# A change to a kernel

A Trainium2 kernel in raw Bass. Each change is traced through the code before it is run; then its result is given, and at the end why.

## The inputs

From the reference program:

~~~python
D_MODEL = 2048
BATCH = 1
SEQ = 256
DEPTH = 1
N_HEADS = 8
HEAD_DIM = 128
ATTN_W = N_HEADS * HEAD_DIM
MOBA_BLOCK = 256
MOBA_TOPK = 3
MOBA_QCHUNK = 64
N_BUCKETS = 32
MAX_DISTANCE = 128
LRU_W = D_MODEL // 2
LRU_BLOCKS = 8
LRU_BW = LRU_W // LRU_BLOCKS
LRU_CONV = 4
LRU_C = 8.0
SC_W = D_MODEL // 2
SC_CONV = 3
D_FF = 4 * D_MODEL
N_BRANCH = 3
EPS = 1e-6
IN_SPLITS = (ATTN_W, ATTN_W, ATTN_W, LRU_W, LRU_W, SC_W, SC_W, SC_W, N_BRANCH * D_MODEL)
N_IN = sum(IN_SPLITS)
SSD_WIDTH = D_MODEL // 2
SSD_HEAD_DIM = 64
SSD_HEADS = SSD_WIDTH // SSD_HEAD_DIM
SSD_GROUPS = 2
SSD_STATE = 128
SSD_CONV = 4
SSD_CHUNK = 128
ATT_WIDTH = D_MODEL - SSD_WIDTH
ATT_HEAD_DIM = 128
ATT_HEADS = ATT_WIDTH // ATT_HEAD_DIM
ATT_KV_HEADS = 4
IDX_HEADS = 16
IDX_HEAD_DIM = 64
IDX_TOPK_MAX = 256
Q_BLOCK = 128
D_FF_2 = 4 * D_MODEL
MIX_WIDTH = SSD_WIDTH + ATT_WIDTH
DT_COL_SCALE = 0.1
N_Z = SSD_WIDTH
N_BC = SSD_GROUPS * SSD_STATE
CONV_CH = SSD_WIDTH + 2 * N_BC
N_DT = SSD_HEADS
def setup_inputs(seed=0):
    out = dict(first_inputs(seed))
    for name, value in second_inputs(seed + 1).items():
        if name != "x":
            out[name + "_2"] = value
    return out
def setup_inputs(seed=0):
    import zlib
    import numpy as np
    out = dict(_drawn_inputs(seed))
    spreads = {}
    factors = {'gate_b': 6.342,
     'rel_table': 3.851,
     'lru_ba': 8.0,
     'lru_bx': 8.0,
     'conv_b_2': 6.881,
     'g_ssd_2': 4.582,
     'g_q_2': 8.0,
     'g_k_2': 8.0,
     'g_kidx_2': 5.306,
     'g_mlp_2': 3.439}
    for name, (base, spread) in spreads.items():
        noise = np.random.default_rng([zlib.crc32(name.encode()), seed]).standard_normal(out[name].shape)
        drawn = base * np.exp(spread * noise) if base else spread * noise
        out[name] = __import__('jax').numpy.asarray(drawn.astype(out[name].dtype))
    for name, factor in factors.items():
        out[name] = (out[name] * factor).astype(out[name].dtype)
    return out
~~~

## The kernel

This version passes the check below. Parts that the changes do not touch are left out, as marked.

~~~python
from contextlib import ExitStack
import numpy as np
import concourse.bass as bass
from concourse import mybir
F32 = mybir.dt.float32
F32R = mybir.dt.float32r
I32 = mybir.dt.int32
ALU = mybir.AluOpType
ACT = mybir.ActivationFunctionType
AX_X = mybir.AxisListType.X
ds = bass.ds
P = 128
T = 256
D = 2048
DT = D // P
KC = 8
CW = KC * P
NSLOT = 4
LEAD = 4
HEADS = 8
FF_GROUPS = 4
EPS = 1e-6
NEG = -1e30
TAKEN = -3e38
QK_SCALE = float(P) ** -0.5
RSQRT_SCALE = 6.2e18
GELU_C0 = 0.7978845608028654
GELU_C1 = GELU_C0 * 0.044715
L1_UNITS = 7
L1_CHUNKS = 16 + 8 * 2 * L1_UNITS
Y_CHUNKS = 16 * 9
OUT_CHUNKS = 32
MLP_CHUNKS = FF_GROUPS * 64
L2_CHUNKS = 90
L2_EVACS = 4 + 8 + 8
B_Y = L1_CHUNKS
B_OUT1 = B_Y + Y_CHUNKS
B_MLP1 = B_OUT1 + OUT_CHUNKS
B_L2 = B_MLP1 + MLP_CHUNKS
B_OUT2 = B_L2 + L2_CHUNKS
B_MLP2 = B_OUT2 + OUT_CHUNKS
CHUNKS = B_MLP2 + MLP_CHUNKS
# ... lines 43 to 49 stand in the diff
G_OUT1 = G_Y + 24
G_MLP1 = G_OUT1 + NG
G_K = G_MLP1 + FF_GROUPS * NG
G_V = G_K + 1
G_OUT2 = G_V + 1
G_MLP2 = G_OUT2 + 3 * NG
GATE_ORDER = (0, 2, 1)
PARAMS = {}
_at = 0
for _name, _n in [
    ("g_mix1", 16), ("gate_b", 48), ("lru_w", 32), ("lru_b", 8), ("lru_ba", 8), ("lru_bx", 8), ("lam", 8),
    ("sc_w", 24), ("g_mlp1", 16), ("final_g", 16), ("g_mix2", 16), ("conv_w", 48), ("conv_b", 12),
    ("g_mlp2", 16), ("g_ssd", 8), ("d_skip", 8), ("g_q", 1), ("g_k", 1), ("g_kidx", 1), ("dt_bias", 16),
    ("a_log", 16),
]:
    PARAMS[_name] = _at
    _at += _n
N_PARAMS = _at
DT_ROW = 96
WI_COL = 64
BLOCK_GROUPS = [(0, 0), (0, 1), (0, 2), (1, 0), (1, 1), (1, 2), (1, 3)]
# ... lines 71 to 78 stand in the diff
for _l, _g in BLOCK_GROUPS:
    for _q in range(2 if (_l, _g) in SECOND_GROUPS else 1):
        BLOCK_PHASES.append((_l, _g, _q))
        for _j in BLOCK_STEPS[_q]:
# ... lines 83 to 88 stand in the diff
        self.base, self.terms = base, terms
    def plus(self, k):
        return At(self.base + k, *self.terms)
    def times(self, k):
        return At(self.base * k, *[(i, s * k) for i, s in self.terms])
    def value(self, k=0):
        v = self.base + k
        for i, step in self.terms:
            v = i * step + v
        return v
    def mod(self, n):
        assert all(s % n == 0 for _, s in self.terms)
        return self.base % n
    def div(self, n):
        assert all(s % n == 0 for _, s in self.terms)
        return At(self.base // n, *[(i, s // n) for i, s in self.terms])
    def least(self):
        return self.base
class Steps:
    def __init__(self, eng, sem, per, rnd):
        self.eng, self.sem, self.per, self.rnd, self.k = eng, sem, per, rnd, 0
    def step(self, ins):
        ins.then_inc(self.sem, 1)
        self.k += 1
        assert self.k <= self.per
    def wait(self, k=None, eng=None):
        (eng or self.eng).wait_ge(self.sem, self.rnd.times(self.per).value(self.k if k is None else k))
class Semaphores:
    def __init__(self, make):
        self.par_landed = make("par_landed")
        self.cst_landed = make("cst_landed")
        self.oh_landed = make("oh_landed")
        self.tab_landed = make("tab_landed")
        self.pads = make("pads")
# ... lines 123 to 128 stand in the diff
        self.fg_landed = make("fg_landed")
        self.rt_ready = make("rt_ready")
        self.rt_copied = make("rt_copied")
        self.t_half = make("t_half")
        self.t_evac = make("t_evac")
        self.turned = make("turned")
        self.ssq_done = make("ssq_done")
        self.x2_done = make("x2_done")
        self.rr_ready = make("rr_ready")
        self.rb_ready = make("rb_ready")
        self.up_copied = make("up_copied")
        self.l1_copied = make("l1_copied")
        self.l1_summed = make("l1_summed")
        self.setup_act = make("setup_act")
        self.setup_dve = make("setup_dve")
        self.sp_dve = make("sp_dve")
        self.sp_act = make("sp_act")
        self.bias_ps = make("bias_ps")
        self.bias_copied = make("bias_copied")
        self.bias_out = make("bias_out")
        self.causal_landed = make("causal_landed")
        self.bias_in = make("bias_in")
# ... lines 151 to 238 left out
def program(nc, x, x_rows, stream, gates, gateb, finalb, params, consts, onehot, table, bias_scratch, out):
    with ExitStack() as ctx:
        top = nc.sbuf_top
        base = (nc.sbuf_base + 63) // 64 * 64
        place = [base]
        def sb(name, words, dt=F32, at=None):
            off = place[0] if at is None else at
            t = nc.alloc_sbuf_tensor_at(name, [P, words], dt, offset=off)
            if at is None:
                place[0] = off + (4 * words + 31) // 32 * 32
                assert place[0] <= top, (name, place[0], top)
            return t[:, :], off
        def psum(name):
            return ctx.enter_context(nc.psum_tensor(name, [P, 512], F32))[:, :]
        raw = sb("raw", NSLOT * CW)[0].rearrange("p (s c) -> p s c", s=NSLOT)
        whi = sb("whi", NSLOT * CW, F32R)[0].rearrange("p (s c) -> p s c", s=NSLOT)
        wlo = sb("wlo", NSLOT * CW, F32R)[0].rearrange("p (s c) -> p s c", s=NSLOT)
        X = sb("X", 2 * D)[0].rearrange("p (h c) -> p h c", h=2)
        a_w = sb("a_w", DT * 2 * T, F32R)[0].rearrange("p (m w) -> p m w", w=2 * T)
        a_hi, a_lo = a_w[:, :, 0:T], a_w[:, :, T:2 * T]
        b_f, at_b = sb("b_w", DT * 2 * T, F32R)
        b_w = b_f.rearrange("p (m w) -> p m w", w=2 * T)
        b_hi, b_lo = b_w[:, :, 0:T], b_w[:, :, T:2 * T]
        br_f, at_br = sb("branches", 12288, F32R)
        br_w = br_f.rearrange("p (r m w) -> p r m w", r=3, w=2 * T)
        br = [[br_w[:, r, :, T * h:T * h + T] for h in range(2)] for r in range(3)]
        def under(start, words):
            place2 = [start]
            def take(name, n):
                t = sb(name, n, F32, at=place2[0])[0]
                place2[0] += (4 * n + 31) // 32 * 32
                assert place2[0] <= start + 4 * words, name
                return t
            return take
        par = sb("par", N_PARAMS)[0]
        cst = sb("cst", 384)[0]
        ident, ones = cst[:, 0:128], cst[:, 128:256]
        tril = cst[:, 256:384]
        par2 = sb("par2", 96)[0]
        m4sp, ba2, bx2 = par2[:, 0:8], par2[:, 8:16], par2[:, 16:24]
        nlam, gb2 = par2[:, 24:32], par2[:, 32:80]
        convh = sb("convh", 60)[0]
        rB = sb("rB", T)[0]
        rn_f, at_rn = sb("rn", 3 * T)
        rn = rn_f.rearrange("p (k t) -> p k t", t=T)
        half = sb("half", 2 * T)[0].rearrange("p (k t) -> p k t", t=T)
        sq = sb("sq", 2 * T)[0].rearrange("p (k t) -> p k t", t=T)
        t1 = sb("t1", T)[0]
        t2 = sb("t2", T)[0]
        L = sb("L", 384)[0]
        PTs = sb("PTs", 384)[0]
        small = sb("small", 8)[0]
        nmx, den, rden = small[:, 0:2], small[:, 2:4], small[:, 4:6]
        wk_f, at_wk = sb("wk", 9 * T)
        wk = wk_f.rearrange("p (k t) -> p k t", t=T)
        tsm = sb("tsm", 48)[0]
        ssq = tsm[:, 0:16].rearrange("p (s h n) -> p s h n", s=2, h=2)
        ss = tsm[:, 16:20].rearrange("p (s h) -> p s h", s=2)
        tv, ty, tw = tsm[:, 20:22], tsm[:, 22:24], tsm[:, 24:26]
        rT, r1T, r2T, rrT, rsq = tsm[:, 26:28], tsm[:, 28:30], tsm[:, 30:32], tsm[:, 32:34], tsm[:, 34:36]
        take = under(at_b, 8192)
        l1 = [HeadTiles(take, k) for k in range(2)]
        l1_c = take("l1_c", T)
        l1_v = take("l1_v", 8 * T).rearrange("p (h c) -> p h c", h=2)
        U = take("bias", HEADS * T).rearrange("p (h t) -> p h t", t=T)
        wg = take("wg", 2 * T).rearrange("p (h t) -> p h t", t=T)
        gth_f, at_gth = sb("gth", 6 * T)
        gth = gth_f.rearrange("p (k t) -> p k t", t=T)
        take = under(at_rn, 9 * T)
        gate = [[take(f"gate{k}{h}", COLS) for h in range(2)] for k in range(2)]
        take = under(at_wk, 9 * T)
        mixt = [take(f"mixt{h}", COLS) for h in range(2)]
        ytmp = take("ytmp", COLS)
        take = under(at_gth, 4 * T)
        gbias = [take(f"gbias{k}", COLS) for k in range(2)]
        W = gth_f.rearrange("p (k e c) -> p k e c", k=2, e=2)
        take = under(at_rn, 9 * T)
        em = take("em", 2 * T)
        zr = take("zr", 2 * T).rearrange("p (k t) -> p k t", t=T)
        zt = take("zt", T)
        take("square", 2 * T)
# ... lines 320 to 334 left out
        zg_f = sb("zg", DT * 2 * T, F32, at=at_b)[0].rearrange("p (m w) -> p m w", w=2 * T)
# ... lines 336 to 370 left out
        rg = take("rg", 8)[:, 0:4].rearrange("p (g h) -> p g h", h=2)
        sums = sb("sums", 3 * COLS, F32, at=at_br)[0]
        sums_hi = sb("sums_hi", 6 * COLS, F32R, at=at_br + 12 * COLS)[0].rearrange("p (k c) -> p k c", k=2)
        sums_lo = sb("sums_lo", 6 * COLS, F32R, at=at_br + 36 * COLS)[0].rearrange("p (k c) -> p k c", k=2)
        mixed_hi = sb("mixed_hi", N_BLOCK * COLS, F32R, at=at_br + 60 * COLS)[0].rearrange("p (k c) -> p k c", c=COLS)
        mixed_lo = sb("mixed_lo", 4 * COLS, F32R, at=at_br + (60 + 4 * N_BLOCK) * COLS)[0].rearrange("p (k c) -> p k c", c=COLS)
        mixed_lo = [mixed_lo[:, k, :] for k in range(4)]
        take = under(at_gth, 6 * T)
        even, mixed = take("even", T), take("mixed", COLS)
        take = under(at_wk, 9 * T)
        parts = [[take(f"part{n}", COLS) for n in range(4)]]
        take = under(at_rn, 5 * T)
        parts.append([take("part4", COLS), take("part5", COLS), sb("part6", COLS, F32, at=at_gth + 12 * T)[0],
                      sb("part7", COLS, F32, at=at_br + 92 * COLS)[0]])
        acc = [psum("acc0"), psum("acc1")]
        pS, pT, pV, pO, pG, pN = (psum(n) for n in ("pS", "pT", "pV", "pO", "pG", "pN"))
        turn = pair_first = (pV, pN)
        def tbanks(i, down=False):
            return (pS, pT) if i.mod(2) else (pO, pG) if down else (acc[0], acc[1])
        s = Semaphores(lambda name: ctx.enter_context(nc.semaphore(name)))
        x_landed = [ctx.enter_context(nc.semaphore(f"x_landed{k}")) for k in range(8)]
        landed = [ctx.enter_context(nc.semaphore(f"landed{k}")) for k in range(NSLOT)]
# ... lines 393 to 398 stand in the diff
            return par[:, ds(k.value(o), 1)] if isinstance(k, At) else par[:, o + k:o + k + 1]
        def block_group(layer, g):
            return BLOCK_GROUPS.index((layer, g)) if (layer, g) in BLOCK_GROUPS else None
        def phase(layer, g, q):
            return BLOCK_PHASES.index((layer, g, q)) if (layer, g, q) in BLOCK_PHASES else None
        def block_tile(p, m):
            return m.base % 2 if p is not None and not m.terms and m.base < 2 * N_BLOCK else None
        def apart(eng):
            eng.nop(nofuse=True)
        def tile(buf, m):
            return buf[:, ds(m.value(), 1), :].rearrange("p a t -> p (a t)")
        def unit_bank(u):
            return acc[(u + 1) % 2]
        def unit_end(u):
            return 2 * u + 9 + (8 if u > 8 else 0)
        block = ctx.enter_context(nc.Block())
        @block.sync
        def _(sp):
            def load(c, slot):
                sp.dma_start(raw[:, slot, :], stream[ds(c, 1)].rearrange("a p c -> (a p) c")).then_inc(landed[slot], 16)
            sp.dma_start(par, params).then_inc(s.par_landed, 16)
            load(0, 0)
            for c in range(1, NSLOT):
# ... lines 422 to 427 left out
            whole = CHUNKS // NSLOT
            with sp.Fori(1, whole) as i:
                for k in range(NSLOT):
                    sp.wait_ge(s.lo_done, i * NSLOT + (k - NSLOT + 1))
                    load(i * NSLOT + k, k)
            for c in range(whole * NSLOT, CHUNKS):
                sp.wait_ge(s.lo_done, c - NSLOT + 1)
                load(c, c % NSLOT)
        @block.gpsimd
        def _(pool):
            for k in range(2):
                nc.gpsimd.memset(l1[k].xr[:, 0:3], 0.0)
                nc.gpsimd.memset(l1[k].cx[:, 0:2], 0.0)
            nc.gpsimd.memset(L, 0.0).then_inc(s.pads, 1)
            for n in range(NG):
                pool.wait_ge(s.lo_done, 5 + 2 * n)
                pool.dma_start(X[:, :, COLS * n:COLS * n + COLS], x_rows[:, :, COLS * n:COLS * n + COLS])\
                    .then_inc(xtok_landed[n], 16)
            pool.wait_ge(s.bias_copied, 1)
            rows = bias_scratch.rearrange("h (p r c) -> (h p) r c", p=16, r=8)
            for k in range(8):
                pool.dma_start(rows[:, k, :], brow).then_inc(s.bias_out, 16)
            pool.wait_ge(s.bias_out, 16 * 8)
            for h in range(HEADS):
                pool.dma_start(U[:, h, :], bias_scratch[h, 128:128 + P * 511].rearrange("(p c) -> p c", c=511)[:, 0:T])\
                    .then_inc(s.bias_in, 16)
            for k in range(2):
                pool.dma_start(wg[:, k, :], gates[:, T * k:T * k + T]).then_inc(wg_landed[k], 16)
            with pool.Fori(1, 4) as i:
                for k in range(2):
                    pool.wait_ge(s.lru_pe, i * 2 + (k - 1))
                    pool.dma_start(wg[:, k, :], gates[:, ds(i * (2 * T) + T * k, T)]).then_inc(wg_landed[k], 16)
            for q in range(4):
                for n, g in enumerate(GATE_ORDER):
# ... lines 462 to 467 stand in the diff
            nc.gpsimd.memset(kibd, 0.0)
            nc.gpsimd.memset(score, 0.0)
            pool.wait_ge(s.mix_ready, 8)
            for k in range(2):
                last = nc.gpsimd.memset(cb[k], 0.0)
            last.then_inc(s.cleared, 1)
            pool.wait_ge(s.bias_in, 16 * HEADS)
            pool.wait_ge(s.crow_ready, 1)
            flat = bias_scratch[0, 0:16 * T]
            pool.dma_start(flat.rearrange("(n t) -> n t", t=T), crow[0:16, :]).then_inc(s.crow_out, 16)
            pool.wait_ge(s.crow_out, 16)
            pool.wait_ge(s.scores_ready, 16)
            for m in range(8):
                if m >= 4:
# ... lines 482 to 487 stand in the diff
            def prep(c):
                c = c.plus(LEAD)
                if c.least() >= CHUNKS:
                    return
                slot = c.mod(NSLOT)
                act.wait_ge(landed[slot], c.div(NSLOT).times(16).value(16))
                if c.least() >= NSLOT:
                    act.wait_ge(s.mm_done, c.value(1 - NSLOT))
# ... lines 496 to 501 stand in the diff
                        act.wait_ge(s.block_done, k - 1)
                    A(sums_hi[:, k % 2, :], sums, ACT.Copy).then_inc(s.sums_hi, 1)
            def norm_in(m, gain):
                A(a_hi[:, m, :], xF[:, m, :], ACT.Copy, scale=pcol(gain, m)).then_inc(s.a_hi_ready, 1)
            def square_x(i, n, base, part=0, ready=None):
                for h in range(2):
                    before = base + (4 if base == 16 else 2) * n + 2 * part + h
                    if before:
                        act.wait_ge(s.ssq_done, before)
                    if i is not None:
                        act.wait_ge(s.t_evac if ready is None else ready, (2 * i if ready is None else 2 * n) + h + 1)
                    A(sq.rearrange("p k t -> p (k t)"), X[:, h, COLS * n:COLS * n + COLS], ACT.Square,
                      accum_out=ssq[:, part, h, n:n + 1]).then_inc(s.ssq_done, 1)
            def norm_hi(stage, n, gain):
                for j in range(2):
                    act.wait_ge(s.turned, 8 * stage + 2 * n + j + 1)
                    for k in range(2):
                        m = 4 * n + 2 * j + k
                        A(a_hi[:, m, :], turn[j][:, T * k:T * k + T], ACT.Copy, scale=pcol(gain, m)).then_inc(s.a_hi_ready, 1)
            def attn_exp(n):
                act.wait_ge(s.nmax_ready, n.value(1))
                A(L[:, 0:128], L[:, 0:128], ACT.Exp, bias=nmx[:, 0:1], accum_out=den[:, 0:1])
                A(L[:, 128:384], L[:, 128:384], ACT.Exp, bias=nmx[:, 1:2], accum_out=den[:, 1:2]).then_inc(s.probs_exp, 1)
            def attn_pt(n):
# ... lines 526 to 528 left out
                A(PTs, pT[:, 0:384], ACT.Copy).then_inc(s.pt_copied, 1)
            def attn_hi(n, dst):
                act.wait_ge(s.pv_done, n.value(1))
                apart(act)
                A(dst, pO[:, 0:T], ACT.Copy).then_inc(s.attn_hi, 1)
            def side1(j, t):
# ... lines 535 to 538 left out
                if j == 2:
                    act.wait_ge(s.lru_pe, t.value(1))
                    apart(act)
                    lru.step(A(wk[:, 1, :], pG[:, 0:T], ACT.Tanh, bias=ba2[:, ds(t.value(), 1)], scale=0.5))
                    lru.step(A(wk[:, 2, :], pG[:, T:2 * T], ACT.Tanh, bias=bx2[:, ds(t.value(), 1)], scale=0.5))
                if j == (3 if t.base == 7 else 4):
                    attn_pt(t)
                if j == 3:
# ... lines 547 to 549 left out
                    lru.step(A(wk[:, 5, :], wk[:, 3, :], ACT.Exp, scale=2.0))
                    lru.step(A(wk[:, 6, :], wk[:, 3, :], ACT.Tanh, scale=-1.0))
                if j == (4 if t.base == 7 else 5):
# ... lines 553 to 562 left out
                if j == 7:
# ... lines 564 to 566 left out
                    A(tile(br[2][0], t), wk[:, 8, :], ACT.Copy).then_inc(s.sc_act, 1)
                    lru_d.wait(14)
                    apart(act)
                    lru.step(A(tile(br[1][0], t), wk[:, 7, :], ACT.Copy))
# ... lines 571 to 579 left out
            A(ba2, par[:, PARAMS["lru_ba"]:PARAMS["lru_ba"] + 8], ACT.Copy, scale=0.5)
            A(bx2, par[:, PARAMS["lru_bx"]:PARAMS["lru_bx"] + 8], ACT.Copy, scale=0.5)
            A(convh, par[:, PARAMS["conv_w"]:PARAMS["conv_w"] + 60], ACT.Copy, scale=0.5)
# ... lines 583 to 593 left out
            def values(g):
                for h, ps in enumerate(tbanks(At(g))):
# ... lines 596 to 600 left out
                    A(l1_v[:, h, COLS * g:COLS * g + COLS], ps, ACT.Copy, scale=rT[:, h:h + 1]).then_inc(s.t_evac, 1)
# ... lines 602 to 607 left out
            for i in range(8):
                for j in range(L1_UNITS):
                    c = At(16 + 2 * L1_UNITS * i + 2 * j)
                    prep(c)
                    if i == 0 and j == 1:
                        act.wait_ge(s.bias_ps, 1)
                        A(brow, pO, ACT.Copy).then_inc(s.bias_copied, 1)
# ... lines 615 to 621 left out
                    A(half[:, a % 2, :], acc[a % 2][:, T:2 * T], ACT.Copy).then_inc(s.l1_copied, 1)
# ... lines 623 to 625 left out
            def mix_hi(q):
                for j in range(2):
                    act.wait_ge(s.turned, q.times(2).value(j + 1))
                    apart(act)
                    A(b_hi[:, ds(q.times(4).value(2 * j), 2), :], turn[j].rearrange("p (k t) -> p k t", t=T), ACT.Copy,
                      scale=0.5).then_inc(s.mix_hi, 1)
            def mix(q, first):
                c, i = q.times(36).plus(B_Y), q.times(6).plus(G_Y)
                def gates(c, i, slot, side=None, turn=False):
                    for j in range(8):
                        prep(c.plus(j))
                        if side is not None and j % 2 == 0:
# ... lines 638 to 640 left out
                    for h in range(2):
                        act.wait_ge(s.t_evac, i.times(2).value(h + 1))
                        A(gate[slot][h], gate[slot][h], ACT.Tanh, scale=0.5).then_inc(s.gate_th, 1)
# ... lines 644 to 665 left out
            def mlp(b, a, i0, layer, stage, gain, before):
                for g in range(FF_GROUPS):
                    p = block_group(layer, g)
                    def up(m):
                        n = m.plus(64 * layer + 16 * g)
                        c, e = m.times(2).plus(b + 64 * g), m.plus(a + 16 * g)
                        first = g == 0 and m.base == 0 and not m.terms
# ... lines 673 to 680 left out
                        A(t1, acc[e.mod(2)][:, T:2 * T], ACT.Copy).then_inc(s.up_copied, 1)
# ... lines 682 to 685 left out
                        A(tile(b_hi, m), even if part == 0 else t2, ACT.Copy).then_inc(s.hid_hi, 1)
                        if part == 1:
                            act.wait_ge(s.mixed_made, N_BLOCK * p + m.base // 2 + 1)
                            A(mixed_hi[:, m.base // 2, :], mixed, ACT.Copy).then_inc(s.mixed_hi, 1)
                    def down(n, last):
# ... lines 691 to 697 left out
                        if last and layer == 1 and n >= LATE_OUT:
                            if n == LATE_OUT and p is not None:
# ... lines 700 to 705 left out
                    fixed = 2 if p is None else 2 * N_BLOCK
                    for m in range(fixed):
                        up(At(m))
                    with act.Fori(fixed // 2, 8 if p is None else 7) as j:
                        up(At(0, (j, 2)))
                        up(At(1, (j, 2)))
                    if p is not None:
# ... lines 713 to 716 left out
            mlp(B_MLP1, A_MLP1, G_MLP1, 0, 1, "g_mlp1", G_OUT1 + NG - 1)
            def l2_prep(c):
                prep(At(B_L2 + c))
            def unit_done(c):
                act.wait_ge(s.mm_done, B_L2 + c + 1)
            def unit_half(u):
# ... lines 723 to 728 left out
                A(sq[:, u % 2, :], unit_bank(u)[:, T:2 * T], ACT.Copy).then_inc(s.u_half, 1)
# ... lines 730 to 740 left out
            def conv_first(n, k):
# ... lines 742 to 745 left out
                A(cv[n % 2], cb[n % 2][:, 3:3 + T], ACT.Identity, scale=convh[:, 36 + k:37 + k],
# ... lines 747 to 752 left out
            def z_tanh(p):
# ... lines 754 to 757 left out
                A(zt, zr[:, p % 2, :], ACT.Tanh, scale=0.5).then_inc(s.z_tanh, 1)
# ... lines 759 to 769 left out
            def y_hi(m):
                act.wait_ge(s.y_done, m + 1)
                apart(act)
                A(b_hi[:, m, :], yzt[m % 2], ACT.Copy, scale=pcol("g_ssd", m)).then_inc(s.gn_hi, 1)
# ... lines 774 to 794 left out
            for n in range(8):
                l2_prep(10 + 2 * n)
                if n == 0:
# ... lines 798 to 802 left out
                    A(kN[:, 0:2, :].rearrange("p k t -> p (k t)"), pV, ACT.Copy, scale=gqk).then_inc(s.k_ready, 1)
                    A(kN[:, 2:4, :].rearrange("p k t -> p (k t)"), pN, ACT.Copy, scale=gqk).then_inc(s.k_ready, 1)
# ... lines 805 to 807 left out
                if n == 2:
# ... lines 809 to 811 left out
                    for h in range(2):
                        r = slice(64 * h, 64 * h + 64)
                        A(kibd[r, T * h:T * h + T], pT[r, 0:T], ACT.Copy, scale=pcol("g_kidx")[r]).then_inc(s.ki_ready, 1)
                if n == 5:
                    act.wait_ge(s.cum_ready, 1)
                    A(crow[0:16, :], pG[0:16, 0:T], ACT.Copy).then_inc(s.crow_ready, 1)
# ... lines 818 to 825 left out
            for h, ps in enumerate((pO, pG)):
# ... lines 827 to 831 left out
                A(vtk[:, h, :], ps, ACT.Copy, scale=f1[:, h:h + 1]).then_inc(s.t_evac, 1)
# ... lines 833 to 844 left out
            def attention_round(c, h, n, k):
                l2_prep(c)
                if h == 0:
                    act.wait_ge(s.cb_pe, 1)
                    A(cbt[:, 0, :], pG[:, 0:384], ACT.Copy)
                    A(cbt[:, 1, :], pO[:, 0:384], ACT.Copy).then_inc(s.cb_act, 1)
# ... lines 851 to 888 left out
            y_hi(7)
            for n in range(NG):
                c = 106 + 4 * n
                if n:
                    square_x(G_OUT2 + 3 + 2 * n, n - 1, 32)
                for j in range(4):
                    l2_prep(c + j)
                    if n and j == 2:
                        norm_hi(3, n - 1, "g_mlp2")
            mlp(B_MLP2, A_MLP2, G_MLP2, 1, 3, "g_mlp2", G_MLP2 - 1)
            act.wait_ge(s.out_landed, 16 * 2 * NG)
        @block.vector
        def _(dve):
            V = nc.vector
            STT, TT, TS = V.scalar_tensor_tensor, V.tensor_tensor, V.tensor_scalar
            MUL, ADD, SUB, MAX, MIN = ALU.mult, ALU.add, ALU.subtract, ALU.max, ALU.min
            def prep(c):
                c = c.plus(LEAD)
                if c.least() >= CHUNKS:
                    return
                slot = c.mod(NSLOT)
                k, second = (None, 0) if c.terms else BLOCK_CHUNKS.get(c.base, (None, 0))
# ... lines 911 to 916 stand in the diff
                        dve.wait_ge(s.block_done, k - 1)
                    dve.wait_ge(s.sums_hi, k + 1)
                    TT(sums_lo[:, k % 2, :], sums, sums_hi[:, k % 2, :].bitcast(F32), SUB).then_inc(s.sums_lo, 1)
            def weight_sums(c, slot, k):
                for e in range(2):
                    dve.wait_ge(landed[slot + e], 16 * ((c + e) // NSLOT + 1))
                if k:
                    dve.wait_ge(s.sums_hi, k)
                    dve.wait_ge(s.sums_lo, k)
                b11, b21 = raw[:, slot, 0:COLS], raw[:, slot, COLS:]
                b12, b22 = raw[:, slot + 1, 0:COLS], raw[:, slot + 1, COLS:]
                d1, d2, d4 = (sums[:, COLS * e:COLS * e + COLS] for e in range(3))
                TT(d1, b12, b11, SUB).then_inc(s.sums_step, 1)
                dve.wait_ge(s.sums_step, 3 * k + 1)
                TT(d2, b22, d1, SUB).then_inc(s.sums_step, 1)
                TT(b12, b22, b12, SUB).then_inc(s.sums_step, 1)
                dve.wait_ge(s.sums_step, 3 * k + 3)
                TT(d4, b21, d2, SUB).then_inc(s.sums_made, 1)
            def evac(a, dst):
                dve.wait_ge(s.l1_copied, a.value(1))
                if a.least() > 0:
                    dve.wait_ge(s.evacuated, a.value())
# ... lines 939 to 973 left out
            def total_squares(ready, parts, k):
                dve.wait_ge(s.ssq_done, ready)
                for part in range(parts):
                    V.tensor_reduce(ss[:, part, :], ssq[:, part], AX_X, ADD).then_inc(s.rr_ready, 1)
                dve.wait_ge(s.rr_ready, k)
            def softplus(dst, src, n, tmp):
# ... lines 980 to 988 left out
                st.step(V.reciprocal(x0, x0))
# ... lines 990 to 1005 left out
            def attn_logits(n, b0, b1):
# ... lines 1007 to 1012 left out
                V.tensor_reduce(nmx[:, 0:1], L[:, 0:128], AX_X, MAX, negate=True)
                V.tensor_reduce(nmx[:, 1:2], L[:, 128:384], AX_X, MAX, negate=True).then_inc(s.nmax_ready, 1)
            def attn_norm(n):
                dve.wait_ge(s.probs_exp, n.value(1))
                V.reciprocal(rden, den).then_inc(s.den_inv, 1)
# ... lines 1018 to 1023 left out
            def side1(j, t, p):
# ... lines 1025 to 1034 left out
                if j == 1:
                    if t.base == 0:
# ... lines 1037 to 1063 left out
                if j == (5 if t.base == 7 else 6):
                    attn_lo(t, tile(br[0][1], t), tile(br[0][0], t))
                if j == 6:
# ... lines 1067 to 1070 left out
                    lru.step(V.tensor_tensor_scan(wk[:, 3, :], wk[:, 4, :], wk[:, 2, :], 0.0, MUL, ADD))
# ... lines 1072 to 1096 left out
            for c in range(3 * NG, 16):
                prep(At(c))
                if c == 14:
                    dve.wait_ge(s.rt_ready, 1)
                    V.tensor_copy(rB, pN[:, 0:T]).then_inc(s.rt_copied, 1)
# ... lines 1102 to 1129 left out
            def mix(q, first):
                c, i = q.times(36).plus(B_Y), q.times(6).plus(G_Y)
                st = Steps(dve, s.mix_dve, 4, q)
                def gates(c, i, n, slot, side=None, turn=False):
                    banks = pair_first if side == 0 else tbanks(i)
                    for j in range(8):
                        if j == 7:
                            dve.wait_ge(gb_landed[n % 2], (q.times(32).value(16 + 8 * n) if n != 1 else q.times(16).value(16)))
                            for h in range(2):
                                evac_tok(c.plus(7), i, h, banks, lambda ps: STT(
                                    gate[slot][h], ps, rT[:, h:h + 1], gbias[n % 2], MUL, ADD))
                        prep(c.plus(j))
                        if side is not None and j % 2 == 0:
# ... lines 1143 to 1145 left out
                def outs(c, i, n, slot):
                    banks = tbanks(i)
                    for j in range(4):
                        if j == 3:
# ... lines 1150 to 1152 left out
                            for h in range(2):
# ... lines 1154 to 1156 left out
                                evac_tok(c.plus(3), i, h, banks, lambda ps: STT(dst, gate[slot][h], 1.0, ps, ADD, MUL))
# ... lines 1158 to 1206 left out
            def part_sums(layer, g, q, banks):
# ... lines 1208 to 1214 left out
                for n in banks:
# ... lines 1216 to 1218 left out
                    else:
                        V.tensor_copy(part, ps).then_inc(s.m_free, 1)
# ... lines 1221 to 1239 left out
            def mlp(b, a, i0, layer, stage, gain):
                for g in range(FF_GROUPS):
                    p = block_group(layer, g)
                    def up(m):
                        n = m.plus(64 * layer + 16 * g)
                        c, e = m.times(2).plus(b + 64 * g), m.plus(a + 16 * g)
                        if g == 0 and m.base == 0 and not m.terms:
                            turned_lo(stage, NG - 1, gain)
                        prep(c)
                        if g == 0 and m.base == 1 and not m.terms:
# ... lines 1250 to 1264 left out
                        if part == 1:
                            mixed_tiles(m.base // 2, N_BLOCK * p + m.base // 2, n.value(1))
# ... lines 1267 to 1293 left out
                    def down(n, last):
                        i = At(i0 + 4 * g + n)
                        for j in range(8):
                            c = At(b + 64 * g + 32 + 8 * n + j)
                            if p is not None and n == 2 and j in (1, 2):
                                part_sums(layer, g, 0, (0, 1) if j == 1 else (2, 3))
                            if p is not None and n == 2 and j == 3:
                                part_mix(1, 0, 3)
                            if p is not None and n == 2 and j in (4, 5):
# ... lines 1303 to 1312 left out
                    fixed = 2 if p is None else 2 * N_BLOCK
# ... lines 1314 to 1329 left out
                    with dve.Fori(fixed // 2, 8 if p is None else 7) as j:
                        up(At(0, (j, 2)))
                        up(At(1, (j, 2)))
                    if p is not None:
# ... lines 1334 to 1336 left out
                        if (layer, g) in SECOND_GROUPS:
# ... lines 1338 to 1340 left out
                    for n in range(0 if p is None else 4 if (layer, g) in SECOND_GROUPS else 2, NG):
                        down(n, g == FF_GROUPS - 1)
            mlp(B_MLP1, A_MLP1, G_MLP1, 0, 1, "g_mlp1")
            def l2_prep(c):
                prep(At(B_L2 + c))
# ... lines 1346 to 1368 left out
            def top(r):
                for h, w in ((0, score[:, 0:128]), (1, score[:, 128:384])):
                    dve.wait_ge(s.topk, 4 * r + 2 * h + 1)
                    V.max(mx8[:, 8 * h:8 * h + 8], w).then_inc(s.topk, 1)
                    dve.wait_ge(s.topk, 4 * r + 2 * h + 2)
                    V.match_replace(w, mx8[:, 8 * h:8 * h + 8], w, TAKEN).then_inc(s.topk, 1)
# ... lines 1375 to 1398 left out
            def attn_logits2(h):
# ... lines 1400 to 1405 left out
                V.tensor_reduce(nmx[:, 0:1], L[:, 0:128], AX_X, MAX, negate=True)
                V.tensor_reduce(nmx[:, 1:2], L[:, 128:384], AX_X, MAX, negate=True).then_inc(s.nmax_ready, 1)
# ... lines 1408 to 1439 left out
            def y_factors(g):
                dve.wait_ge(s.y_stat, 4 * g + 4)
                V.tensor_reduce(yst[:, 0, :], pN[:, 32 + 8 * g:40 + 8 * g].rearrange("p (m h) -> p h m", h=2), AX_X, ADD)\
# ... lines 1443 to 1456 left out
            step(V.tensor_copy(f1, rrT))
            step(TT(f2, rrT, rrT, MUL))
            for dst, scale in ((f_k, 1.0 / 128), (f_ki, 1.0 / 64), (f_wi, 1.0 / 32)):
                step(TS(dst, f2, scale, None, MUL))
# ... lines 1461 to 1467 left out
            for h, t in enumerate((sq.rearrange("p k t -> p (k t)"), k_square)):
                dve.wait_ge(s.k_sq, h + 1)
                step(V.tensor_reduce(v[:, h, :], t.rearrange("p (n c) -> p n c", n=4), AX_X, ADD))
# ... lines 1471 to 1480 left out
            V.tensor_copy(rB, pN[:, 0:T]).then_inc(s.rt_copied, 1)
# ... lines 1482 to 1488 left out
            step(V.tensor_reduce(kv, kk[:, :, 0:64], AX_X, ADD))
# ... lines 1490 to 1590 left out
            def out_part(c, i, n, factor):
                for h in range(2):
                    xg = X[:, h, COLS * n:COLS * n + COLS]
                    if factor is None:
                        evac_tok(At(B_L2 + c), At(i), h, tbanks(At(i)), lambda ps: STT(xg, xg, r1T[:, h:h + 1], ps, MUL, ADD))
                    else:
                        evac_tok(At(B_L2 + c), At(i), h, tbanks(At(i)), lambda ps: STT(xg, ps, factor[:, h:h + 1], xg, MUL, ADD))
# ... lines 1598 to 1606 left out
                y_lo(3 + j)
                l2_prep(c + 2)
                if j == 1:
                    y_factors(0)
                out_part(c + 3, G_OUT2 + j, j, None)
                if j == 3:
                    y_out(7)
                l2_prep(c + 3)
            y_lo(7)
            for n in range(NG):
                for g in range(2):
                    c = 106 + 4 * n + 2 * g
                    l2_prep(c)
                    if n == 0 and g == 1:
                        y_factors(1)
                    if n and g:
                        turned_lo(3, n - 1, "g_mlp2")
                    i = G_OUT2 + 4 + 2 * n + g
                    dve.wait_ge(s.t_evac, 2 * i if g else 2 * (G_OUT2 + n) + 2)
                    out_part(c + 1, i, n, rg[:, g, :])
                    l2_prep(c + 1)
            mlp(B_MLP2, A_MLP2, G_MLP2, 1, 3, "g_mlp2")
# ... lines 1629 to 1634 stand in the diff
                if start and a.least() >= 2:
                    pe.wait_ge(s.evacuated, a.value(-1))
                for k in range(KC):
                    if late is not None and k % 2 == 0:
                        pe.wait_ge(s.a_ready, late + k0 + k + 2)
                    wh, wl = (w[:, slot, P * k:P * k + P] for w in (whi, wlo))
                    low = lambda: MM(ps[:, 0:T], wl, wide[:, k0 + k, 0:T], start=False, stop=False, skip_group_check=True)
                    if k % 2:
                        low()
                    last = MM(ps, wh, wide[:, k0 + k, :], start=start and k == 0, stop=not start and k == KC - 1, skip_group_check=True)
                    if k % 2 == 0:
                        low()
                last.then_inc(s.mm_done, 1)
            def half_unit(c, u, half):
                if half == 0 and u >= 2:
                    pe.wait_ge(s.u_sum, u - 1)
                c, ps = At(B_L2 + c), unit_bank(u)
                slot = c.mod(NSLOT)
                pe.wait_ge(s.lo_done, c.value(1))
                for k in range(KC):
                    wh, wl = (w[:, slot, P * k:P * k + P] for w in (whi, wlo))
                    m = 8 * half + k
                    low = lambda: MM(ps[:, 0:T], wl, a_w[:, m, 0:T], start=False, stop=False, skip_group_check=True)
                    if k % 2:
                        low()
                    last = MM(ps, wh, a_w[:, m, :], start=half == 0 and k == 0, stop=half == 1 and k == KC - 1, skip_group_check=True)
                    if k % 2 == 0:
                        low()
# ... lines 1663 to 1669 stand in the diff
                    if units is not None:
                        pe.wait_ge(s.evacuated, units + h)
                    ps = banks[h]
                    for k in range(2):
                        hi, lo = (src[:, k0 + k, T * w + P * h:T * w + P * h + P] for w in range(2))
                        wh, wl = (w[:, slot, COLS * k:COLS * k + COLS] for w in (whi, wlo))
                        MM(ps, hi, wh, start=first and k == 0, stop=False)
                        MM(ps, hi, wl, start=False, stop=False)
                        end = MM(ps, lo, wh, start=False, stop=(last or (corner and h == 1)) and k == 1)
                    if last and h == 0:
                        end.then_inc(s.t_half, 1)
                end.then_inc(s.mm_done, 1)
            def block_step(c, j, i, g, layer, q):
                slot, k, p, r = c % NSLOT, BLOCK_CHUNKS[c][0], block_group(layer, g), phase(layer, g, q)
                first, end_parts = j == BLOCK_STEPS[q][0], j == BLOCK_STEPS[q][-1]
                last = end_parts and q == 0
                d1, d2, d4 = ([w[:, k % 2, COLS * e:COLS * e + COLS] for w in (sums_hi, sums_lo)] for e in range(3))
                s1, s2, s3, s4 = ([w[:, P * e:P * e + P] for w in (mixed_hi[:, j, :], mixed_lo[j])] for e in range(4))
                a = lambda r, h: [b_w[:, 2 * j + r, T * w + P * h:T * w + P * h + P] for w in range(2)]
                w = lambda e, r: [x[:, slot + e, COLS * r:COLS * r + COLS] for x in (whi, wlo)]
                c11, c21 = tbanks(At(i), True)
                c12 = tbanks(At(i + 1), True)[0]
# ... lines 1692 to 1696 left out
                pe.wait_ge(s.lo_done, c + 1)
# ... lines 1698 to 1706 left out
                pe.wait_ge(s.lo_done, c + 2)
# ... lines 1708 to 1725 left out
            def turn_x(i, n, ready=None):
                turn_cols(lambda h, k: X[:, h, COLS * n + P * k:COLS * n + P * k + P],
                          lambda h: (s.t_evac, 2 * i + h + 1) if ready is None else (ready, 2 * n + h + 1))
# ... lines 1729 to 1750 left out
            def side1(j, t, p):
# ... lines 1752 to 1763 left out
                if j == (2 if t.base == 7 else 3):
                    attn_transpose(t)
                if j == (3 if t.base == 7 else 4):
                    v = l1_v[:, :, P * t.base:P * t.base + P]
# ... lines 1768 to 1774 left out
            for k in range(WARM):
# ... lines 1776 to 1798 left out
            def mix(q, first):
                c, i = q.times(36).plus(B_Y), q.times(6).plus(G_Y)
                def gates(c, i, side=None, turn=False):
                    banks = pair_first if side == 0 else tbanks(i)
                    for j in range(8):
# ... lines 1804 to 1809 left out
                        if side is not None and j % 2:
# ... lines 1811 to 1846 left out
            def mlp(b, a, i0, layer, stage, before):
                pe.wait_ge(s.t_evac, 2 * before)
                for g in range(FF_GROUPS):
                    def up(m):
                        c, e = m.times(2).plus(b + 64 * g), m.plus(a + 16 * g)
                        first = g == 0 and m.base == 0 and not m.terms
# ... lines 1853 to 1858 left out
                    if g and (layer, g - 1) in BLOCK_GROUPS:
                        pe.wait_ge(s.m_free, 4 * phase(layer, g - 1, 1 if (layer, g - 1) in SECOND_GROUPS else 0) + 4)
# ... lines 1861 to 1865 left out
                    pairs = 0 if p is None else 2 if (layer, g) in SECOND_GROUPS else 1
                    for q in range(pairs):
                        for t in range(8):
                            c, k, i = b + 64 * g + 32 + 16 * q + 2 * t, BLOCK_ORDER[q][t], i0 + 4 * g + 2 * q
                            if k in BLOCK_STEPS[q]:
# ... lines 1871 to 1877 left out
                    for n in range(2 * pairs, NG):
                        i = At(i0 + 4 * g + n)
                        for j in range(8):
# ... lines 1881 to 1883 left out
                            if layer == 0 and g == FF_GROUPS - 1 and n and j == 1:
                                if n > 1:
                                    pe.wait_ge(s.a_ready, 32 + 4 * (n - 1))
                                turn_x(i.base - 1, n - 1, s.x2_done)
            mlp(B_MLP1, A_MLP1, G_MLP1, 0, 1, G_OUT1 + NG - 1)
# ... lines 1889 to 1942 left out
            for j in range(8):
# ... lines 1944 to 1946 left out
                chunk_tok(At(B_L2 + j), At(G_K), (pO, pG), a_w, 2 * j, j == 0, j == 7)
# ... lines 1948 to 1971 left out
            for j in range(8):
# ... lines 1973 to 1975 left out
                chunk_tok(At(B_L2 + 26 + j), At(G_V), (pO, pG), a_w, 2 * j, j == 0, j == 7)
# ... lines 1977 to 2022 left out
            def out_chunk(c, i, k0, first, last, units=None):
                chunk_tok(At(B_L2 + c), At(i), tbanks(At(i)), b_w, k0, first, last, units)
# ... lines 2025 to 2050 left out
            mlp(B_MLP2, A_MLP2, G_MLP2, 1, 3, G_MLP2 - 1)
# ... lines 2052 to 2070 left out
def kernel(**inputs):
    import concourse.bacc as bacc
    from concourse.bass_utils import run_bass_kernel_spmd
    a = {n: np.asarray(v) for n, v in inputs.items()}
# ... lines 2075 to 2084 left out
    def mlp(layer, up, down):
        u, d = blocks(up), panels(down)
        for g in range(FF_GROUPS):
            yield u[16 * g:16 * g + 16]
            if (layer, g) in BLOCK_GROUPS:
                for k in BLOCK_ORDER[0]:
                    yield d[0:2, 8 * g + k]
                if (layer, g) in SECOND_GROUPS:
                    for k in BLOCK_ORDER[1]:
# ... lines 2094 to 2099 left out
    small = np.concatenate([w2[:, 5648:5728], w2[:, 2544:2576]], 1)
    small = np.concatenate([small, np.zeros((D, P - small.shape[1]), np.float32)], 1)
# ... lines 2102 to 2104 left out
    parts += [wide(3600, 4112), blocks(small), cols(4624, 5648), wide(4112, 4624)]
# ... lines 2106 to 2115 left out
    stream = np.concatenate([p.reshape(-1, P, CW) for p in parts])
    assert stream.shape[0] == CHUNKS
# ... lines 2118 to 2132 left out
    arrays = {
        "x": a["x"][0].T.reshape(DT, P, T).transpose(1, 0, 2),
        "x_rows": a["x"][0].reshape(2, P, D).transpose(1, 0, 2),
        "stream": stream,
# ... lines 2137 to 2144 left out
    arrays = {n: np.ascontiguousarray(v) for n, v in arrays.items()}
    nc = bacc.Bacc("TRN2", target_bir_lowering=False, num_devices=1)
    aps = [nc.dram_tensor(n, v.shape, F32, kind="ExternalInput").ap() for n, v in arrays.items()]
# ... lines 2148 to 2150 left out
    program(nc, by["x"], by["x_rows"], by["stream"], by["gates"], by["gateb"], by["finalb"], by["params"], by["consts"], by["onehot"], by["table"], scratch, out)
# ... lines 2152 to 2154 left out
~~~

## The check

Each version is built for the chip and then run in the instruction-level simulator with its race detector on. The run must end, and the outputs must be finite and agree with the reference within bounds. A version can fail by a data race, a semaphore race, a deadlock, NaN or inf, wrong values, a read of memory that it has not written, or a refusal by the build. The simulator fills memory that was never written with NaN and refuses most reads of bytes that still belong to an earlier tile. The race detector takes semaphore waits and drains, with what follows from them, as order. Queue order serves between TensorE's matmuls and transposes, except in the row-tile case below; on another engine it does not order a compute instruction's write after an earlier compute instruction's read, whatever the distance. It also counts as data races, when nothing orders them, two engines on one PSUM bank and 32-partition quadrant, reads included; two matmuls from different row tiles of one tiling mode into one bank and quadrant; and two Pool instructions in which different Q7 cores both read or both write the same 16 partitions, the cores being counted from each operand's start partition. A wait on an engine's compute instruction covers its earlier compute instructions. Most reads of SBUF or PSUM bytes last written under another tensor's name are refused, padding included.

## Change 1, to the kernel above

~~~diff
--- before.py
+++ after.py
@@ -43,7 +43,7 @@
 A_MLP1 = 8 * L1_UNITS
 A_L2 = A_MLP1 + FF_GROUPS * 16
 A_MLP2 = A_L2 + L2_EVACS
-WARM = 5
+WARM = 8
 COLS = 512
 NG = D // COLS
 G_Y = 2
@@ -71,8 +71,8 @@
 SECOND_GROUPS = BLOCK_GROUPS[:-1]
 N_BLOCK = 4
 LATE_OUT = 2
-BLOCK_ORDER = ((4, 0, 5, 1, 6, 2, 7, 3), (3, 4, 0, 5, 1, 2, 6, 7))
-BLOCK_STEPS = ((0, 1, 2, 3), (0, 1, 2))
+BLOCK_ORDER = ((4, 0, 5, 1, 6, 2, 7, 3), (4, 0, 5, 1, 2, 3, 6, 7))
+BLOCK_STEPS = ((0, 1, 2, 3), (0, 1, 2, 3))
 BLOCK_PHASES = []
 BLOCK_CHUNKS = {}
 BLOCK_COUNT = 0
@@ -83,6 +83,13 @@
             for _e in range(2):
                 BLOCK_CHUNKS[(B_MLP2 if _l else B_MLP1) + 64 * _g + 32 + 16 * _q + 2 * BLOCK_ORDER[_q].index(_j) + _e] = (BLOCK_COUNT, _e)
             BLOCK_COUNT += 1
+ADD_CHUNKS = {}
+for _l, _g in SECOND_GROUPS:
+    for _q in range(2):
+        for _t in range(8):
+            if BLOCK_ORDER[_q][_t] not in BLOCK_STEPS[_q]:
+                ADD_CHUNKS[(B_MLP2 if _l else B_MLP1) + 64 * _g + 32 + 16 * _q + 2 * _t + 1] = len(ADD_CHUNKS)
+NADD = 4
 BLOCK_CHUNKS_AFTER = [sum(len(BLOCK_STEPS[q]) for _, _, q in BLOCK_PHASES[:r + 1]) for r in range(len(BLOCK_PHASES))]
 class At:
     def __init__(self, base, *terms):
@@ -123,6 +130,7 @@
         self.hi_done = make("hi_done")
         self.lo_done = make("lo_done")
         self.mm_done = make("mm_done")
+        self.minus_hi = make("minus_hi")
         self.evacuated = make("evacuated")
         self.a_hi_ready = make("a_hi_ready")
         self.a_ready = make("a_ready")
@@ -393,6 +401,7 @@
         cumb_landed = [ctx.enter_context(nc.semaphore(f"cumb_landed{k}")) for k in range(4)]
         xtok_landed = [ctx.enter_context(nc.semaphore(f"xtok_landed{n}")) for n in range(NG)]
         wg_landed = [ctx.enter_context(nc.semaphore(f"wg_landed{k}")) for k in range(2)]
+        lo_added = [ctx.enter_context(nc.semaphore(f"lo_added{k}")) for k in range(NADD)]
         gb_landed = [ctx.enter_context(nc.semaphore(f"gb_landed{k}")) for k in range(2)]
         def pcol(name, k=0):
             o = PARAMS[name]
@@ -462,6 +471,12 @@
                     if q or n == 2:
                         pool.wait_ge(s.t_evac, 2 * G_Y + 12 * q + (-2, -8, 2)[n])
                     pool.dma_start(gbias[n % 2], gateb[:, D * g + COLS * q:D * g + COLS * q + COLS]).then_inc(gb_landed[n % 2], 16)
+            def add_weights(low, high):
+                for c, k in ADD_CHUNKS.items():
+                    if low <= c < high:
+                        pool.wait_ge(s.minus_hi, k + 1)
+                        pool.dma_start(wlo[:, c % NSLOT, :], stream[c], accum_op=ALU.add).then_inc(lo_added[k % NADD], 16)
+            add_weights(B_MLP1, B_L2)
             pool.wait_ge(s.m_added, 8)
             pool.dma_start(fgB, finalb).then_inc(s.fg_landed, 16)
             pool.dma_start(masks, consts[:, 384:896]).then_inc(s.causal_landed, 16)
@@ -482,6 +497,7 @@
                     pool.wait_ge(s.ssd_exp, m - 3)
                 pool.dma_start(cumb[:, m % 4, :], flat[2 * T * m:2 * T * m + 2 * T].unsqueeze(0).to_broadcast([P, 2 * T]))\
                     .then_inc(cumb_landed[m % 4], 16)
+            add_weights(B_MLP2, CHUNKS)
         @block.scalar
         def _(act):
             A = nc.scalar.activation
@@ -496,6 +512,8 @@
                 k, second = (None, 0) if c.terms else BLOCK_CHUNKS.get(c.base, (None, 0))
                 if second:
                     act.wait_ge(s.sums_made, k + 1)
+                if not c.terms and c.base in ADD_CHUNKS:
+                    A(wlo[:, slot, :], raw[:, slot, :], ACT.Copy, scale=-1.0).then_inc(s.minus_hi, 1)
                 A(whi[:, slot, :], raw[:, slot, :], ACT.Copy).then_inc(s.hi_done, 1)
                 if second:
                     if k >= 2:
@@ -911,6 +929,9 @@
                 if k is not None and not second:
                     weight_sums(c.base, slot, k)
                 dve.wait_ge(s.hi_done, c.value(1))
+                if not c.terms and c.base in ADD_CHUNKS:
+                    V.memset(small[:, 6:7], 0.0).then_inc(s.lo_done, 1)
+                    return
                 TT(wlo[:, slot, :], raw[:, slot, :], whi[:, slot, :].bitcast(F32), SUB).then_inc(s.lo_done, 1)
                 if second:
                     if k >= 2:
@@ -1629,6 +1650,12 @@
         @block.tensor
         def _(pe):
             MM = nc.tensor.matmul
+            def weights_ready(c):
+                k = None if c.terms else ADD_CHUNKS.get(c.base)
+                if k is None:
+                    pe.wait_ge(s.lo_done, c.value(1))
+                else:
+                    pe.wait_ge(lo_added[k % NADD], 16 * (k // NADD + 1))
             def chunk_wide(c, a, wide, k0, start=True, late=None):
                 slot, ps = c.mod(NSLOT), acc[a.mod(2)]
                 pe.wait_ge(s.lo_done, c.value(1))
@@ -1663,7 +1690,7 @@
                 last.then_inc(s.mm_done, 1)
             def chunk_tok(c, i, banks, src, k0, first, last, units=None, corner=False):
                 slot = c.mod(NSLOT)
-                pe.wait_ge(s.lo_done, c.value(1))
+                weights_ready(c)
                 for h in range(2):
                     if first and i.least() >= 2:
                         pe.wait_ge(s.t_evac, i.times(2).value(h - 3))
~~~

### Trace

1. The hunks in order.
- `WARM` goes from 5 to 8, a PE warm-up loop count.
- `BLOCK_ORDER[1]` becomes `(4,0,5,1,2,3,6,7)` and `BLOCK_STEPS[1]` gains step 3. `BLOCK_CHUNKS` and `BLOCK_COUNT` follow.
- `ADD_CHUNKS` maps the second chunk of each non-block step of the `SECOND_GROUPS` to a number; `NADD = 4`.
- New semaphores are `minus_hi` and `lo_added[0..3]`.
- Pool gains `add_weights`, an accumulating DMA of `stream[c]` into `wlo[:, c % NSLOT, :]`, called for the layer-1 MLP and for the layer-2 MLP.
- ACT `prep` gains a write of `wlo` with scale -1 before the `whi` copy.
- DVE `prep` replaces the subtraction by a memset of `small[:, 6:7]` that increments `lo_done`.
- PE gains `weights_ready`, and `chunk_tok` calls it instead of waiting on `lo_done`.

2. The numbering. `SECOND_GROUPS` has 6 entries. For q=0, steps 4, 5, 6, 7 stand at t=0, 2, 4, 6, giving group offsets 33, 37, 41, 45. For q=1 they stand at t=0, 2, 6, 7, giving 49, 53, 61, 63. That is 8 per group, 48 in all, k=0..47. Every such chunk is odd, so its slot is 1 or 3. None is in `BLOCK_CHUNKS`, so the early return on DVE skips no `second` work.

3. Is the value of `wlo` right? ACT rounds -raw into float32r, giving -hi, and the DMA adds the original word from `stream[c]`, giving w - hi. `weight_sums` rewrites `raw` only in block chunk pairs, and the DMA reads DRAM anyway. The Trainium skill's DMA page confines accumulate and cast to GpSimd issue, and this DMA is issued from `pool`. The operand choice matches that. A ScalarE multiply by an immediate -1 from SBUF to SBUF is legal as well.

4. Can the ACT write of `wlo` hit a live reader? For chunk c, ACT waits `mm_done >= c-3`, so chunk c-4 of the same slot has finished its matmuls. Those matmuls followed either the DVE write or the full `lo_added` count of that chunk. The old contents are finished with.

5. Raw slot reuse. SP reloads the slot after `lo_done >= c+1`. The DVE memset that supplies that increment follows `dve.wait_ge(s.hi_done, c.value(1))`, and the `hi_done` activation stands after the negation on ACT, so both raw reads are covered. `lo_done` still rises once per chunk, so later thresholds keep their counts.

6. The DMA semaphores. k=0 uses `lo_added[0]` with threshold 16, k=1 uses `[1]` with 16, k=4 uses `[0]` with 32, and k=47 uses `[3]` with 16*12=192. Could k and k+4 be in flight together? Chunk k+4 lies at least 12 chunks later. ACT signals its `minus_hi` only after matmuls at least 8 chunks past chunk k, and those follow PE's wait for chunk k. One DMA at a time per semaphore.

7. Does Pool stall the program? `add_weights(B_MLP1, B_L2)` follows the gate bias loads, whose last wait is on mix evacuations that precede the MLP. `add_weights(B_MLP2, CHUNKS)` follows the `cumb` loads. The printed waits show no cycle. Pool needs `minus_hi = k+1`, which ACT gives after `landed` and `mm_done` of chunk c-4.

8. The new block step. Steps 1, 2, 3 now stand at t=3, 4, 5. `sums_hi[:, k % 2]` is reused only behind `act.wait_ge(s.block_done, k - 1)`, which covers block k-2. `mixed_lo` has four entries, so `mixed_lo[3]` exists and was already used at q=0. `block_step` derives its first and last from `BLOCK_STEPS[q]`. Part of its bank waits lie in left-out lines 1692-1725, so bank handling there stays undecided.

9. The scratch memset. `small` has 8 words; `nmx`, `den` and `rden` take 0..5, so column 6 is free. For chunks four apart, the later load waits on the earlier `lo_done`, ordering the two memsets. Offsets 61 and 63 are only two apart: load 63 waits for `lo_done` of chunk 59. Two same-engine writes then have no printed semaphore path. The statement of the check speaks of write after read only, so this remains a lesser doubt.

10. Who orders `whi` for an added chunk? The readers in `chunk_tok` are `MM(ps, hi, wh, ...)` and `MM(ps, lo, wh, ...)`, with `wh` from `whi[:, slot]`. Before the change PE waited `lo_done >= c+1`. DVE gives that after `hi_done >= c+1`, so `whi` was complete.
For an added chunk PE waits only `pe.wait_ge(lo_added[k % NADD], 16 * (k // NADD + 1))`. That DMA was issued after `pool.wait_ge(s.minus_hi, k + 1)`. `minus_hi` is attached to the negation, which stands on the line before `A(whi[:, slot, :], raw[:, slot, :], ACT.Copy).then_inc(s.hi_done, 1)`. A wait on a compute instruction covers the engine's earlier compute instructions, and the `whi` copy is the later one.

11. Trying k=0, chunk B_MLP1+33, slot 1. ACT finishes the negation and `minus_hi` becomes 1. Pool issues its DMA, `lo_added[0]` reaches 16, and PE starts. In this chain nothing requires `hi_done` to have reached c+1.
Could another PE wait bring it in? The preceding chunk waits `lo_done >= c`, which covers the `whi` copy of chunk c-1 only. In `chunk_tok`, `t_evac` is waited on when `first`, here for an evacuation that DVE issues before its `prep` of this chunk, and `units` concerns `evacuated`. `lo_done >= c+2` is waited on only after these matmuls. Middle case k=20 (third group, offset 41, `lo_added[0]` at 96) and last case k=47 (offset 63, 192) have the same wait in `weights_ready`.
The DMA takes about 2 µs by the Trainium skill's DMA page. A 1024-element ACTIVATE takes about 1 µs, so the values would probably come out right. Elapsed time is no order for the detector, however, so the ACT write and the PE read of `whi[:, slot]` stand unordered in SBUF.

12. Weighing. The `lo` arithmetic, DMA counts, raw reuse and Pool order hold in the printed lines. The unordered `whi` read exists for all 48 added chunks and is met first in the layer-1 MLP. The close memsets are a weaker doubt of the same class. The forecast is a data race on `whi`, between ACT's copy and PE's matmul.

Verdict before the run: it fails with a data race (chance of passing: 8 in 100).

### Result

The version failed with a data race.

~~~text
RaceCondition: Single-core race (core 0)
READ(whi_50) without proper synchronization with prior op WRITE(whi_50) which is Activation instruction #624, but this READ is only synchronized with Activation instructions through #623.
Prior Instruction I-2054 : ACT Activation out=[dt.float32r@whi_50_set+1024:[[4096, 128], [1, 1024]]] in=[dt.float32@raw_49_set+1024:[[4096, 128], [1, 1024]], 0, 1, 0] func=ActivationFunctionType.Copy  update:S[hi_done]++1
Current Instruction I-16122 :  PE Matmult wait:S[t_evac]>=59 out=[dt.float32@pS_set:[[512, 128], [1, 512]]] in=[dt.float32r@whi_50_set+1024:[[4096, 128], [1, 512]], dt.float32r@b_w_54_set+4096:[[8192, 128], [1, 128]]] start_tensor_calc=True stop_tensor_calc=False tile_size=(128, 128) tile_position=(0, 0) 
~~~

## Trying a fix

Steps 10 and 11 found it: Activation #624 is the `whi` copy, unordered before the PE read at `whi_50_set+1024`, slot 1, of chunk B_MLP1+33. `weights_ready` dropped `lo_done` for added chunks; restoring it beside `lo_added` keeps the negation first, which raw reuse needs.

~~~diff
--- before.py
+++ after.py
@@ -1653,7 +1653,6 @@
             def weights_ready(c):
                 k = None if c.terms else ADD_CHUNKS.get(c.base)
-                if k is None:
-                    pe.wait_ge(s.lo_done, c.value(1))
-                else:
+                pe.wait_ge(s.lo_done, c.value(1))
+                if k is not None:
                     pe.wait_ge(lo_added[k % NADD], 16 * (k // NADD + 1))
             def chunk_wide(c, a, wide, k0, start=True, late=None):
~~~

`lo_done >= c+1` comes from the DVE memset, which waited for `hi_done >= c+1`, so the `whi` copy is ordered before all 48 added chunks; `lo_added` still covers `wlo`. No count changes, and the wait is the one PE had before, so no new cycle arises. The remaining risk is a hidden second fault: the fourth q=1 block step, whose bank waits are partly left out, or the close memsets of `small`. Chance of passing: 85 in 100.

The patched version failed with a data race.

~~~text
RaceCondition: Single-core race (core 0)
WRITE(small_68) without proper synchronization with prior op WRITE(small_68) which is DVE instruction #983, but this WRITE is only synchronized with DVE instructions through #980.
Prior Instruction I-7383 : DVE Memset wait:S[hi_done]>=366 out=[dt.float32@small_68_set+6:[[8, 128], [1, 1]]] mode=Const constant=0  update:S[lo_done]++1
Current Instruction I-7387 : DVE Memset wait:S[hi_done]>=368 out=[dt.float32@small_68_set+6:[[8, 128], [1, 1]]] mode=Const constant=0  update:S[lo_done]++1
~~~

### A second try, on top of the first

The first fault is gone: the `whi` read no longer appears, and the doubt of step 9 that it hid now shows. `hi_done >= 366` and `>= 368` belong to the DVE memsets of chunks 365 and 367, which are B_MLP1+61 and B_MLP1+63 with B_MLP1 = 128+144+32 = 304. Both write `small[:, 6:7]`. The second one's wait reaches back through ACT's `landed` wait to SP's load of 367, issued after `lo_done >= 364`, which covers chunk 363. Prior #983, chunk 365, lies past the covered #980. Offsets four or more apart are covered by that chain, so only this pair, once in each of the six groups, is open. The change's memset line set it off. A repair must wait for chunk c-2's completion, `lo_done >= c-1`; that needs no assumption about a free second column.

~~~diff
--- before.py
+++ after.py
@@ -931,4 +931,5 @@
                 dve.wait_ge(s.hi_done, c.value(1))
                 if not c.terms and c.base in ADD_CHUNKS:
+                    dve.wait_ge(s.lo_done, c.value(-1))
                     V.memset(small[:, 6:7], 0.0).then_inc(s.lo_done, 1)
                     return
~~~

For chunk 367 the new wait is `lo_done >= 366`, the increment of chunk 365's own memset, so the two writes are ordered; earlier added chunks lie further back and are covered too. DVE waits only for its own earlier instructions, so no deadlock arises and no count changes. What remains is the end of the first four-step q=1 phase, later groups and the values, with left-out bank handling as the main unknown. Chance of passing: 84 in 100.

The patched version passed the check.

The passing run confirms both waits in the simulator; the patched version was not run on a chip. Together they cure the two races. The second wait is needed at only six of its 48 places; at the others the slot-reuse chain already orders the memsets. Try 2's "A repair must wait" is too strong: separate scratch columns for 365 and 367 would also remove that conflict.

## Why change 1 failed

The check's rule that a wait on an engine's compute instruction covers its earlier compute instructions decides the first fault: a semaphore on the negation cannot cover a copy issued after it. Before the change PE's wait on `lo_done` protected the read, since DVE raises it behind `hi_done`. On a chip only time separates the two: about 3.2 µs for 512 KiB by the Trainium skill's DMA fit, which is for a plain load, against about 1.04 µs for the copy by its ScalarE formula. Harm is not run and not settled.

The second fault rests on the check's statement that the detector takes semaphore waits and drains as order, and grants queue order between TensorE's matmuls and transposes, except in the row-tile case. Neither a wait that covers the first nor a drain stood between these two DVE writes of one place: the slot-reuse chain reaches only chunks four or more apart. Before the change each DVE `prep` wrote its `lo_done` result into the chunk's own slot of `wlo`, so chunks two apart shared no bytes. Both memsets store zero in a column that no printed line reads, so wrong values are not to be expected from this pair. By the printed lines the second wait therefore answers the check's rule of order and changes no value.

The trace in hindsight. Steps 10 and 11 decided the first fault, and the run named the chunk that step 11 tried first. Step 9 saw the second but weighed it too low: "speaks of write after read only" passes over the sentence that grants queue order to TensorE, and the run refused the two DVE writes.

Step 11 is false in "Middle case k=20 (third group, offset 41": 20 - 16 = 4 is the fifth entry, offset 49; its semaphore and threshold 96 are right. Its "The DMA takes about 2 µs" gives the fixed cost alone; the page's fit gives about 3.2 µs for the 512 KiB of one chunk. Step 12's "exists for all 48 added chunks" goes beyond the run, which names one read, and beyond the printed lines, since some of PE's waits in the MLP are left out. Steps 7 and 8 rested on printed waits with lines missing; the patched version, with the same Pool order and block steps, settles both for the simulator.

To carry over. When a wait on one product of a `prep` step is replaced by a wait on a DMA chain, check that the chain starts after every buffer the matmul reads is written, or keep a wait that covers the others; here the semaphore sat on the negation, one instruction before the `whi` copy. Off TensorE, dummy writes that carry a semaphore need order too where they share a place: unless a wait or a drain already orders them, give each its own place or add a wait on the last one or a drain.
